# A change to a kernel

A Trainium2 kernel in raw Bass. Each change is traced through the code before it is run; then its result is given, and at the end why.

## The inputs

From the reference program:

~~~python
D_MODEL = 2048
BATCH = 1
SEQ = 256
DEPTH = 1
DEC_BATCH = 8
DEC_SEQ = 8
PAST_LEN = 2048
PAGE_SIZE = 128
RWKV_WIDTH = D_MODEL // 2
HEAD_DIM = 64
N_HEADS = RWKV_WIDTH // HEAD_DIM
POOL_WIDTH = D_MODEL // 2
POOL_WINDOWS = (2, 4, 8, 16)
N_POOL_GROUPS = len(POOL_WINDOWS)
POOL_GROUP = POOL_WIDTH // N_POOL_GROUPS
POOL_BUF = max(POOL_WINDOWS) - 1
PLE_DIM = 256
DECAY_RANK = max(32, int(round(1.8 * D_MODEL ** 0.5 / 32)) * 32)
AAA_RANK = max(32, int(round(1.8 * D_MODEL ** 0.5 / 32)) * 32)
MV_RANK = max(32, int(round(1.3 * D_MODEL ** 0.5 / 32)) * 32)
N_BRANCH = 2
IN_COLS = 4 * RWKV_WIDTH + 2 * POOL_WIDTH + N_BRANCH * D_MODEL
RMS_EPS = 1e-6
GN_EPS = 64e-5
DECAY_SCALE = 0.606531
kernel_name = "rwkv7_pool_gated_hybrid_step"
_drawn_inputs = setup_inputs
def setup_inputs(seed: int = 0) -> dict:
    key = jax.random.key(seed)
    ks = iter(jax.random.split(key, 48))
    nrm = lambda shape, s: jax.random.normal(next(ks), shape, jnp.float32) * s
    uni = lambda shape: jax.random.uniform(next(ks), shape, jnp.float32)
    L, R, P, D = DEPTH, RWKV_WIDTH, POOL_WIDTH, D_MODEL
    return {
        "x_prompt": nrm((BATCH, SEQ, D), 1.0),
        "x_sample": nrm((DEC_BATCH, DEC_SEQ, D), 1.0),
        "state_wkv": nrm((L, DEC_BATCH, N_HEADS, HEAD_DIM, HEAD_DIM), 0.3),
        "state_shift": nrm((L, DEC_BATCH, D), 1.0),
        "state_pool": nrm((L, DEC_BATCH, POOL_BUF, P), 1.0),
        "p_prompt": nrm((L, BATCH, SEQ, PLE_DIM), 1.0),
        "p_sample": nrm((L, DEC_BATCH, DEC_SEQ, PLE_DIM), 1.0),
        "norm_pre": 1.0 + nrm((L, D), 0.05),
        "norm_post": 1.0 + nrm((L, D), 0.05),
        "w_in": nrm((L, D, IN_COLS), D ** -0.5),
        "mu_rkv": uni((L, 3, R)),
        "mu_lora": uni((L, 3, D)),
        "w0": nrm((L, R), 1.0),
        "w1": nrm((L, D, DECAY_RANK), D ** -0.5),
        "w2": nrm((L, DECAY_RANK, R), 0.5 * DECAY_RANK ** -0.5),
        "a0": nrm((L, R), 0.1),
        "a1": nrm((L, D, AAA_RANK), D ** -0.5),
        "a2": nrm((L, AAA_RANK, R), 0.5 * AAA_RANK ** -0.5),
        "v0": nrm((L - 1, R), 0.1),
        "v1": nrm((L - 1, D, MV_RANK), D ** -0.5),
        "v2": nrm((L - 1, MV_RANK, R), 0.5 * MV_RANK ** -0.5),
        "k_k": 0.85 + nrm((L, R), 0.05),
        "k_a": 1.0 + nrm((L, R), 0.05),
        "r_k": nrm((L, R), 0.1),
        "ln_w": 1.0 + nrm((L, R), 0.05),
        "ln_b": nrm((L, R), 0.01),
        "pool_w": nrm((L, N_POOL_GROUPS, POOL_GROUP, POOL_GROUP), POOL_GROUP ** -0.5),
        "pool_scale": 1.0 + nrm((L, P), 0.05),
        "w_branch": nrm((L, N_BRANCH, R, D), R ** -0.5),
        "w_out": nrm((L, D, D), D ** -0.5),
        "w_ple": nrm((L, PLE_DIM, D), PLE_DIM ** -0.5),
        "w_ple_gate": nrm((L, D, D), D ** -0.5),
    }
def setup_inputs(seed=0):
    import zlib
    import numpy as np
    out = dict(_drawn_inputs(seed))
    spreads = {}
    factors = {'k_k': 19.081, 'ln_b': 21.841, 'pool_scale': 2.856, 'ln_w': 4.417}
    for name, (base, spread) in spreads.items():
        noise = np.random.default_rng([zlib.crc32(name.encode()), seed]).standard_normal(out[name].shape)
        drawn = base * np.exp(spread * noise) if base else spread * noise
        out[name] = __import__('jax').numpy.asarray(drawn.astype(out[name].dtype))
    for name, factor in factors.items():
        out[name] = (out[name] * factor).astype(out[name].dtype)
    return out
~~~

## The kernel

This version passes the check below. Parts that the changes do not touch are left out, as marked.

~~~python
from contextlib import ExitStack
import numpy as np
import concourse.bass as bass
from concourse import mybir
F32 = mybir.dt.float32
F32R = mybir.dt.float32r
BF16 = mybir.dt.bfloat16
ALU = mybir.AluOpType
ACT = mybir.ActivationFunctionType
ds = bass.ds
P = 128
D = 2048
KT = D // P
R = 1024
PAIRS = R // P
HD = 64
TP = 256
NB = 8
TB = 8
# ... lines 20 to 25 stand in the diff
PLE = 256
EMB = 8
BUF = 15
WINDOWS = (2, 4, 8, 16)
PGROUP = R // len(WINDOWS)
DECAY = 0.606531
RMS_EPS = 1e-6
GN_EPS = 64e-5
ROUNDS = 2
LEVELS = 4
# ... lines 36 to 62 left out
def _columns(table, *widths):
    at = 0
    for name, width in widths:
        table[name] = (at, at + width)
        at += width
    return at
N_CF = _columns(CF, ("ident", P), ("istk", HD), ("ones2", P), ("mean2", P), ("meand", P), ("segment", T),
                ("batch", NB), ("eps", 2), ("count", 4 * 16))
N_CM = _columns(CM, ("quads", T), ("incl", T), ("strict", 2 * T), ("lower", 2 * T), ("level", LEVELS * T))
def shape_constants():
    f = np.zeros((P, N_CF), np.float32)
    p = np.arange(P)
    head, row = p // HD, p % HD
# ... lines 76 to 79 left out
    put(CF, f, "istk", (row[:, None] == np.arange(HD)[None]))
    same = head[:, None] == head[None]
    put(CF, f, "ones2", same * 1.0)
    put(CF, f, "mean2", same / HD)
# ... lines 84 to 102 left out
    def diagonal(x):
        x = np.broadcast_to(x, (P, G, C))[:, :, None, :] & (head[:, None, None, None] == np.arange(2)[None, None, :, None])
# ... lines 105 to 108 left out
def build(nc, x_prompt, x_sample, state_wkv, state_shift, state_pool, p_prompt, p_sample, norm_pre, norm_post,
# ... lines 110 to 112 left out
    with ExitStack() as ctx:
        base = (nc.sbuf_base + 31) // 32 * 32
        used = {}
        def at(word, name, shape, dt=F32):
            size = int(np.prod(shape[1:])) * (2 if dt == BF16 else 4)
            used[name] = (word, word + (size + 3) // 4)
            return nc.alloc_sbuf_tensor_at(name, list(shape), dt, offset=base + 4 * word)
        class Region:
            def __init__(self, start):
                self.next = start
            def take(self, name, shape, dt=F32):
                t = at(self.next, name, shape, dt)
                self.next = (used[name][1] + 7) // 8 * 8
                return t
# ... lines 127 to 142 left out
        r1 = Region(arena)
# ... lines 144 to 155 left out
        dh = at(used["xt"][0], "dh", [P, KT * T])
        ht = r0.take("ht", [P, 2, D])
        xw = at(used["ht"][0], "xw", [P, 4, T])
# ... lines 159 to 163 left out
        lw1 = at(ya_start, "lw1", [P, KT, RANK])
        la1 = at(used["lw1"][1], "la1", [P, KT, RANK])
        aBD = r1.take("aBD", [P, G, 2, C])
        bBD = r1.take("bBD", [P, G, 2, C])
        kBD = r1.take("kBD", [P, G, 2, C])
        vBD = r1.take("vBD", [P, G, 2, C])
        ABD = r1.take("ABD", [P, G, 2, C])
        AKBD = r1.take("AKBD", [P, G, 2, C])
        YBD = r1.take("YBD", [P, G, 2, C])
        BtBD = r1.take("BtBD", [P, G, 2, C])
        KtBD = r1.take("KtBD", [P, G, 2, C])
        VtBD = r1.take("VtBD", [P, G, 2, C])
# ... lines 176 to 182 stand in the diff
        aS = r1.take("aS", [P, T])
        sg = r1.take("sg", [P, T])
        cl = r1.take("cl", [P, T])
        rn = r1.take("rn", [P, T])
        pd = r1.take("pd", [P, T])
        pi = r1.take("pi", [P, T])
        kf = r1.take("kf", [P, T])
        bv = r1.take("bv", [P, T])
        kkn = r1.take("kkn", [P, T])
# ... lines 192 to 197 left out
        Vs = r1.take("Vs", [P, G, C])
        Us = r1.take("Us", [P, G, C])
        Ss = r1.take("Ss", [P, G, C])
        Sd = r1.take("Sd", [P, C])
        RHS = r1.take("RHS", [P, 2, C])
        Zs = r1.take("Zs", [P, 2, C])
        tail4 = r1.take("tail4", [P, 2, 2, C])
        tails = r1.take("tails", [P, 2, C])
        xpB = at(used["sq"][0], "xpB", [P, NB, C])
# ... lines 207 to 213 stand in the diff
        uS = r1.take("uS", [P, 8, T])
        r2 = Region(used["gS"][1])
        gt = r2.take("gt", [P, 4, T])
        ue = r2.take("ue", [P, 2, EXT])
        win_a = r2.take("win_a", [P, 2, EXT])
        win_b = r2.take("win_b", [P, 2, EXT])
        spt = r2.take("spt", [NB * BUF, R])
        utok = at(used["spt"][0], "utok", [NB * TB + BUF, R])
        pw = r2.take("pw", [P, 8, PGROUP])
        head = r2.take("head", [P, 2, 16])
# ... lines 224 to 227 left out
        gsig = at(used["ybl"][0], "gsig", [P, 8 * T])
        ue1 = at(used["ybh"][0], "ue1", [P, 2, EXT])
        ue2 = at((used["ue1"][1] + 7) // 8 * 8, "ue2", [P, 2, EXT])
        assert used["ue2"][1] <= used["ybh"][1]
        ues = (ue, ue1, ue2, ue)
        ytmp = at(used["t1"][0], "ytmp", [P, 2, T])
        mh = at(ya_start, "mh", [P, KT * T], F32R)
        r3 = Region(used["gt"][1])
        ml = r3.take("ml", [P, KT * T], F32R)
        ga = r3.take("ga", [P, 2, T])
        assert r3.next <= used["yah"][0] and r2.next <= used["uS"][0]
        r4 = Region(used["uS"][0])
        gb = r4.take("gb", [P, 2, T])
        sacc = r4.take("sacc", [P, T])
        mm_ = at(used["t1"][0], "mm", [P, 2, T])
        xT = at(used["yah"][0], "xT", [P, KT * T])
        o2 = at(used["ybh"][0], "o2", [P, KT * T])
# ... lines 245 to 249 left out
        emb = at(used["ml"][0], "emb", [P, EMB, T])
        wple0 = r4.take("wple0", [P, EMB - 2, 2 * P])
        assert r5.next <= used["gt"][1]
        g3 = ga
        ytk = at(ya_start, "ytk", [P, 2, 3 * P])
        xt2 = at(used["hh"][0], "xt2", [P, 3, D])
        pt = at(used["xt2"][1], "pt", [P, 3, PLE])
        x1h = at(used["hh"][0], "x1h", [P, KT * T], F32R)
        x1l = at(used["hl"][0], "x1l", [P, KT * T], F32R)
        end = max(b for _, b in used.values())
        room = (nc.sbuf_usable_end if not callable(nc.sbuf_usable_end) else nc.sbuf_usable_end())
        assert base + 4 * end <= room, (base + 4 * end, room)
        assert used["S0n"][0] >= used["xw"][1] and used["S0n"][1] <= used["hT"][0]
        assert used["pt"][1] <= used["hl"][1] and used["la1"][1] <= used["gp"][1]
        acc = [ctx.enter_context(nc.psum_tensor(f"acc{i}", [P, 512], F32)) for i in range(2)]
        B01, B23, B45 = [ctx.enter_context(nc.psum_tensor(f"wide{i}", [P, 1024], F32)) for i in range(3)]
# ... lines 266 to 274 stand in the diff
            sbd_ready ubd_ready end_ps o_ps o_ready send_ps dev_ready dsq_ready var_ps sd_done y_done yah_ready gsil_ready
            gsig_ready yb_ready gates_ready yb_done utok_ps sb_ready m_ready mh_ready so_ready xT_ps pT_ps emb_done sacc_ready ssq_ps srt
            x1h_ready g3_ready yt_ps par_ready chain h_rows h_split hl_done kk_ps kk_rn rk_ready kkn_ready rh_ready rk_ps
            bv_ready score_ps ark_ready t_ps t_ready m_ps rhs_ps rhs_ready u_ps u_ready
            s_ps xpb_ready mean_ps mixed pyb_ps ybl_ready mb_ready ml_ready o2_ready x1l_ready g3m yo_ready raw0 raw1
            raw2 raw3 dve_step waits""".split():
            sems[name] = ctx.enter_context(nc.semaphore(name))
        s = sems
        def cfs(name):
            a, b = CF[name]
# ... lines 285 to 289 left out
        def half(q):
            return slice(HD * q, HD * q + HD)
# ... lines 292 to 305 left out
        def _(sp):
            def load(view, k0, col, count, j, free=True):
# ... lines 308 to 311 left out
                sp.dma_start(wraw[:, slot, :].rearrange("p (k n) -> p k n", k=KC),
                             view[:, k0:k0 + KC, ds(col, P)]).then_inc(s[f"raw{slot}"], 16)
# ... lines 314 to 356 left out
        def _(pool):
            gp_ = nc.gpsimd
            def wait_alone(name, value):
                pool.wait_ge(s[name], value)
                pool.sem_inc(s["waits"], 1)
            pool.wait_ge(s["x_in1"], 16)
            pool.dma_start(cm[:, :], const_m).then_inc(s["map_in"], 16)
            pool.dma_start(lw1[:, :, :], w1[0].rearrange("(k p) n -> p k n", p=P)).then_inc(s["map_in"], 16)
            pool.dma_start(la1[:, :, :], a1[0].rearrange("(k p) n -> p k n", p=P)).then_inc(s["map_in"], 16)
            gp_.memset(zsh[:, 0:1], 0.0).then_inc(s["filled"], 1)
            def pair_params(q):
                gp_.tensor_copy(cur_p[:, :], par[:, :].rearrange("p (n q) -> p n q", q=PAIRS)[:, :, ds(q, 1)]
                                .rearrange("p n q -> p (n q)")).then_inc(s["cur_p_ready"], 1)
            def pair_loads(q):
# ... lines 371 to 390 stand in the diff
                src = hlastT[:, P * n:P * (n + 1)]
                pool.dma_start(shift_prompt[0, 0].rearrange("(k p) -> k p", p=P)[8 * n:8 * n + 8, :],
                               src[0:8, :]).then_inc(s["rows_out"], 16)
                for k in range(8):
                    pool.dma_start(shift_sample[0, :, P * (8 * n + k):P * (8 * n + k + 1)],
                                   src[8 + NB * k:8 + NB * (k + 1), :]).then_inc(s["rows_out"], 16)
# ... lines 397 to 406 stand in the diff
                wait_alone("cur_m_ready", r + 1)
                wait_alone("acc_free", r * TILES_STEP + (ACC_STEP + TILES_STEP))
                for h in range(2):
                    gp_.tensor_copy(vBD[half(h), :, h, :], grp(vS)[half(h)]).then_inc(s["vbd_ready"], 1)
                wait_alone("vbd_ready", r * 2 + 2)
                wait_alone("a_ready", r + 1)
                gp_.tensor_scalar(kf[:, :], aS[:, :], cur_m[:, K_A:K_A + 1], cur_m[:, OM_KA:OM_KA + 1],
                                  ALU.mult, ALU.add).then_inc(s["kf_ready"], 1)
                wait_alone("kf_ready", r * 2 + 1)
                gp_.tensor_tensor(kf[:, :], kf[:, :], kS[:, :], ALU.mult).then_inc(s["kf_ready"], 1)
                wait_alone("sg_ready", r + 1)
                gp_.tensor_tensor(sg[:, :], sg[:, :], gS[:, :], ALU.mult).then_inc(s["sgs_ready"], 1)
                wait_alone("exp_ready", r * 3 + 3)
                gp_.tensor_tensor(aS[:, :], aS[:, :], pi[:, :], ALU.mult).then_inc(s["api_ready"], 1)
                wait_alone("api_ready", r + 1)
                pl = pd[:, TP:T].rearrange("p (b t) -> p b t", t=TB)[:, :, TB - 1:TB]
                gp_.tensor_tensor(zr[:, :, 2 * TB:2 * TB + C], istk.unsqueeze(1).to_broadcast([P, NB, C]),
                                  pl.to_broadcast([P, NB, C]), ALU.mult).then_inc(s["dpl_ready"], 1)
                wait_alone("dpl_ready", r + 1)
                for h in range(2):
                    gp_.tensor_tensor(kBD[half(h), :, h, :], grp(kf)[half(h)], grp(pi)[half(h)],
                                      ALU.mult).then_inc(s["kbd_ready"], 1)
                wait_alone("kbd_ready", r * 2 + 2)
            def mix_sample(r):
                wait_alone("bbd_ready", r * 2 + 2)
                pl = pd[:, TP:T].rearrange("p (b t) -> p b t", t=TB)[:, :, TB - 1:TB]
                for n, t in enumerate((bBD, kBD)):
                    gp_.tensor_tensor(tail4[:, n].rearrange("p h (b t) -> p h b t", t=TB),
                                      t[:, G - 1].rearrange("p h (b t) -> p h b t", t=TB),
                                      pl.unsqueeze(1).to_broadcast([P, 2, NB, TB]), ALU.mult).then_inc(s["tail_ready"], 1)
            def mix_out(r):
                wait_alone("tails_ready", r * 2 + 2)
                bm = cfs("batch").unsqueeze(2).to_broadcast([P, NB, C])
                gp_.tensor_tensor(xpK[:, :, :], tails[:, 1, :].unsqueeze(1).to_broadcast([P, NB, C]), bm,
                                  ALU.mult).then_inc(s["xpk_ready"], 1)
                wait_alone("end_ready", r + 1)
                for h in range(2):
                    pool.dma_start(wkv_prompt[0, 0][ds(r * 2 + h, 1)].rearrange("h i j -> (h i) j"),
                                   eo[half(h), half(h)]).then_inc(s["eout"], 16)
                wait_alone("send_ready", r + 1)
                for h in range(2):
                    pool.dma_start(wkv_sample[0].rearrange("b h i j -> i b h j")[:, :, ds(r * 2 + h, 1), :]
                                   .rearrange("i b h j -> i b (h j)"), so[half(h), :, :]).then_inc(s["sout"], 16)
                wait_alone("eout", r * 32 + 32)
                wait_alone("sout", r * 32 + 32)
            with pool.Fori(1, PAIRS) as q:
                r = q - 1
                wait_alone("acc_free", q * TILES_STEP + ACC_STEP)
                pair_params(q)
# ... lines 456 to 462 stand in the diff
            mix(PAIRS - 1)
            mix_sample(PAIRS - 1)
            mix_out(PAIRS - 1)
            pool.wait_ge(s["y_done"], PAIRS)
            pool.dma_start(spt[:, :], state_pool[0].rearrange("b t c -> (b t) c")).then_inc(s["pool_in"], 16)
            for t in ues[0:3]:
                gp_.memset(t[:, :, 0:BUF], 0.0).then_inc(s["filled"], 1)
            def halo_tokens(g):
                u = uS[:, 2 * g:2 * g + 2, :]
                gp_.tensor_copy(ues[g][:, :, BUF:BUF + TP], u[:, :, 0:TP]).then_inc(s["filled"], 1)
                gp_.tensor_copy(ues[g][:, :, BUF + TP:EXT].rearrange("p k (b t) -> p k b t", b=NB)[:, :, :, BUF:BUF + TB],
                                u[:, :, TP:T].rearrange("p k (b t) -> p k b t", b=NB)).then_inc(s["filled"], 1)
# ... lines 475 to 477 left out
            pool.dma_start(pool_sample[0, :, 0:BUF - TB, :], state_pool[0, :, TB:BUF, :]).then_inc(s["rows_out"], 16)
# ... lines 479 to 481 left out
            gp_.tensor_tensor(yal[:, :], yf[:, :], yah[:, :].bitcast(F32), ALU.subtract).then_inc(s["yal_ready"], 1)
            pool.wait_ge(s["gsig_ready"], 1)
            gp_.tensor_tensor(gp[:, :, :].rearrange("p k t -> p (k t)"), gp[:, :, :].rearrange("p k t -> p (k t)"),
                              gsig[:, :], ALU.mult).then_inc(s["gsil_ready"], 1)
            pool.wait_ge(s["utok_ev"], 2)
            pool.dma_start(pool_prompt[0, 0], utok[0:BUF, :]).then_inc(s["rows_out"], 16)
            for b in range(NB):
                pool.dma_start(pool_sample[0, b, BUF - TB:BUF, :],
                               utok[BUF + TB * b:BUF + TB * (b + 1), :]).then_inc(s["rows_out"], 16)
            for m in range(8):
                pool.wait_ge(s["yb_done"], m + 1)
                gp_.tensor_tensor(ybl[:, m * T:(m + 1) * T], ytmp[:, m % 2, :], ybh[:, m * T:(m + 1) * T].bitcast(F32),
                                  ALU.subtract).then_inc(s["ybl_ready"], 1)
            pool.wait_ge(s["rows_out"], 16 * (18 + 1 + 1 + NB))
            pool.wait_ge(s["chunk_used"], BASE_OUT)
            pool.dma_start(xt2[:, 0, :], x_prompt[0, 0:P, :]).then_inc(s["x2_in"], 16)
            pool.dma_start(xt2[:, 1, :], x_prompt[0, P:TP, :]).then_inc(s["x2_in"], 16)
            pool.dma_start(xt2[0:NB * TB, 2, :], x_sample.rearrange("b t d -> (b t) d")).then_inc(s["x2_in"], 16)
            pool.dma_start(pt[:, 0, :], p_prompt[0, 0, 0:P, :]).then_inc(s["x2_in"], 16)
            pool.dma_start(pt[:, 1, :], p_prompt[0, 0, P:TP, :]).then_inc(s["x2_in"], 16)
            pool.dma_start(pt[0:NB * TB, 2, :], p_sample[0].rearrange("b t d -> (b t) d")).then_inc(s["x2_in"], 16)
# ... lines 503 to 506 left out
            for k in range(KT):
                pool.wait_ge(s["xT_ready"], k + 1)
                pool.wait_ge(s["x1a"], k + 1)
                gp_.tensor_tensor(xT[:, T * k:T * (k + 1)], xT[:, T * k:T * (k + 1)], o2[:, T * k:T * (k + 1)],
                                  ALU.add).then_inc(s["x1b"], 1)
            def store(n, m):
                wait_alone("ytk_ready", n * 4 + 2 * m + 2)
                col = n * (2 * P) + m * P
                pool.dma_start(y_prompt[0].rearrange("(a p) d -> p a d", p=P)[:, :, ds(col, P)],
                               ytk[:, m, 0:2 * P].rearrange("p (a n) -> p a n", a=2)).then_inc(s[f"y_out{m}"], 16)
                pool.dma_start(y_sample.rearrange("b t d -> (b t) d")[:, ds(col, P)],
# ... lines 518 to 525 left out
            with pool.Fori(EMB // 2, KT // 2 - 1) as n:
                for m in range(2):
                    wait_alone("ple_ps", n * 2 + m + 1)
                    pool.dma_start(wple[:, m, :].rearrange("p (k n) -> p k n", k=2),
                                   wple_v[:, :, ds(n * (2 * P) + (m + 2) * P, P)]).then_inc(s[f"wple_in{m}"], 16)
# ... lines 531 to 536 left out
        def _(act):
            A = nc.scalar
            def split_hi(count, j, rounds):
                slot = j % SLOTS
                act.wait_ge(s[f"raw{slot}"], rounds * 16 + 16)
                if not (isinstance(count, int) and count + j < SLOTS):
                    act.wait_ge(s["chunk_used"], count + j - (SLOTS - 1))
                A.copy(wh[:, slot, :], wraw[:, slot, :]).then_inc(s["hi_ready"], 1)
# ... lines 545 to 547 left out
            def evac_mixed(mu, bank, used_chunks, last):
                act.wait_ge(s["chunk_used"], used_chunks)
                act.wait_ge(s["acc_free"], last)
                act.wait_ge(s["cur_p_ready"], mu[1])
# ... lines 552 to 567 left out
            A.copy(ht[NB * TB:NB * TB + NB, 0, :], xt[NB * TB:NB * TB + NB, 2, :]).then_inc(s["act_start"], 1)
            for c in range(4):
                act.wait_ge(s["hT_done"], 8 + 2 * (c + 1))
                A.copy(hh[:, 4 * c * TS:4 * (c + 1) * TS], hT[:, 4 * c * TS:4 * (c + 1) * TS]).then_inc(s["hh_done"], 1)
            act.wait_ge(s["dh_done"], 4)
            act.wait_ge(s["last_ps"], 2)
            A.copy(hlastT[:, 0:P], B[4][0:72, 0:P]).then_inc(s["last_done"], 1)
            A.copy(hlastT[:, P:2 * P], B[5][0:72, 0:P]).then_inc(s["last_done"], 1)
# ... lines 576 to 579 left out
            for j in range(CH_FIRST):
                if j + AHEAD >= SLOTS:
                    ahead(0, 0, j)
                if j % 2 == 1 and j < 7:
                    n = j // 2
                    act.wait_ge(s["chunk_used"], 2 * n + 2)
                    if n:
                        act.wait_ge(s["acc_free"], n)
                    act.wait_ge(s["cur_p_ready"], 1)
                    act.wait_ge(s["filled"], 1)
# ... lines 590 to 593 left out
                    A.mul(zb[:, :, 1:TB], bank[:, TP:T].rearrange("p (b t) -> p b t", t=TB)[:, :, 0:TB - 1], m)
                    A.mul(zb[:, :, 0], bank[:, T:TS], m).then_inc(s["zsh_ready"], 1)
            act.wait_ge(s["xw_used"], 2 * KT)
            A.activation(t1[:, :], B[0][0:RANK, 0:T], ACT.Tanh).then_inc(s["act_start"], 1)
            A.copy(la[:, :], B[1][0:RANK, 0:T]).then_inc(s["act_start"], 1)
            def mix(r, q):
                def go(j):
                    ahead(q * CH_STEP + BASE_STEP, q * (CH_STEP // SLOTS) + BASE_STEP // SLOTS, j)
                def out(n):
                    tile_out(q, n)
# ... lines 604 to 611 stand in the diff
                A.activation(sg[:, :], gS[:, :], ACT.Sigmoid).then_inc(s["sg_ready"], 1)
                act.wait_ge(s["kk_max"], r + 1)
                A.activation(rn[:, :], rn[:, :], ACT.Sqrt).then_inc(s["kk_norm"], 1)
                act.wait_ge(s["cum_ready"], r + 1)
                A.activation(pi[:, :], cl[:, :], ACT.Exp, scale=DECAY).then_inc(s["exp_ready"], 1)
                A.activation(pd[:, :], cl[:, :], ACT.Exp, scale=-DECAY).then_inc(s["exp_ready"], 1)
                act.wait_ge(s["cumx_ready"], r + 1)
                A.activation(pm[:, :], pm[:, :], ACT.Exp, scale=-DECAY).then_inc(s["exp_ready"], 1)
                go(1)
                act.wait_ge(s["vt_ps"], r + 1)
                A.copy(VtBD[:, :, :, :].rearrange("p g h c -> p (g h c)"), B45[:, 0:2 * T])
                for h in range(2):
                    A.copy(Vs[half(h)], B45[half(h), 0:2 * T].rearrange("p (g h c) -> p g h c", g=G, h=2)[:, :, h, :]
                           ).then_inc(s["vs_ready"], 1)
                act.wait_ge(s["ah_ready"], r + 1)
                for h in range(2):
                    A.copy(aBD[half(h), :, h, :], ar[half(h), 0, :].rearrange("p (g c) -> p g c", g=G))
                act.wait_ge(s["bh_ready"], r + 1)
                for h in range(2):
                    A.copy(bBD[half(h), :, h, :], grp(bU)[half(h)]).then_inc(s["bbd_ready"], 1)
                go(2)
                out(0)
# ... lines 634 to 640 stand in the diff
                go(3)
                act.wait_ge(s["bt_ps"], r + 1)
                A.copy(BtBD[:, :, :, :].rearrange("p g h c -> p (g h c)"), B45[:, 0:2 * T])
                act.wait_ge(s["kt_ps"], r + 1)
                A.copy(KtBD[:, :, :, :].rearrange("p g h c -> p (g h c)"), B23[:, 0:2 * T])
                go(4)
                out(1)
                for n in range(1, LEVELS):
                    go(4 + n)
# ... lines 650 to 652 left out
                for h in range(2):
                    A.copy(YBD[half(h), :, h, :], Y[half(h)]).then_inc(s["ybd_ready"], 1)
                act.wait_ge(s["tail_ps"], r + 1)
                for h in range(2):
                    A.copy(tails[half(h)], B[5][half(h), 0:4 * C].rearrange("p (n h c) -> p n h c", n=2, h=2)[:, :, h, :]
                           ).then_inc(s["tails_ready"], 1)
# ... lines 659 to 665 left out
                for h in range(2):
                    A.copy(UBD[half(h), :, h, :], Us[half(h)]).then_inc(s["ubd_ready"], 1)
                act.wait_ge(s["s_ready"], r * GP + GP)
                for h in range(2):
                    A.copy(SBD[half(h), 0:GP - 1, h, :], Ss[half(h), 0:GP - 1, :]).then_inc(s["sbd_ready"], 1)
                for h in range(2):
                    A.copy(EndBD[half(h), h, :], Ss[half(h), GP - 1, :]).then_inc(s["endbd_ready"], 1)
                go(10)
                act.wait_ge(s["o_ps"], r + 1)
                A.copy(O_s[:, :], B[4][:, 0:T]).then_inc(s["o_ready"], 1)
                act.wait_ge(s["end_ps"], r + 1)
                A.copy(eo[:, :], B[0][:, 0:P]).then_inc(s["end_ready"], 1)
# ... lines 678 to 687 left out
            def high_y(m):
                act.wait_ge(s["yb_ready"], m + 1)
                A.copy(ybh[:, m * T:(m + 1) * T], ytmp[:, m % 2, :]).then_inc(s["yb_done"], 1)
            early(0)
            act.wait_ge(s["y_done"], PAIRS)
            A.copy(yah[:, :], yf[:, :]).then_inc(s["yah_ready"], 1)
            act.wait_ge(s["acc_free"], ACC_ALL)
# ... lines 695 to 700 left out
            for j in range(2, 10):
                if j % 2 == 0:
                    g = j // 2 - 1
                    act.wait_ge(s["chunk_used"], BASE_EARLY + j)
                    A.activation(gt[:, g, :], acc[g % 2][:, 0:T], ACT.Sigmoid).then_inc(s["gates_ready"], 1)
                early(j)
                if j == 3:
                    act.wait_ge(s["utok_ps"], 4)
                    for n in range(2):
                        A.copy(utok[:, 512 * n:512 * (n + 1)], B[4 + n][0:NB * TB + BUF, :]).then_inc(s["utok_ev"], 1)
# ... lines 711 to 717 left out
            for i in range(EARLY):
# ... lines 719 to 721 left out
                A.copy(mh[:, T * i:T * (i + 1)], mm_[:, i % 2, :]).then_inc(s["mh_ready"], 1)
            with act.Fori(EARLY // 2, KT // 2) as n:
                for m in range(2):
                    i = n * 2 + m
                    bank = [acc[0], acc[1]] if m == 0 else [B[2], B[3]]
                    for j in range(CH_MERGE):
                        ahead(n * (2 * CH_MERGE) + BASE_MERGE, n * (2 * CH_MERGE // SLOTS) + BASE_MERGE // SLOTS,
                              CH_MERGE * m + j)
                        if j == 2:
                            act.wait_ge(s["chunk_used"], i * CH_MERGE + BASE_MERGE + 2)
                            A.activation(ga[:, m, :], bank[0][:, 0:T], ACT.Sigmoid)
                        if j == 4:
                            act.wait_ge(s["chunk_used"], i * CH_MERGE + BASE_MERGE + 4)
                            A.activation(gb[:, m, :], bank[1][:, 0:T], ACT.Sigmoid).then_inc(s["sb_ready"], 1)
                    act.wait_ge(s["m_ready"], i + 1)
                    A.copy(mh[:, ds(n * (2 * T) + m * T, T)], mm_[:, m, :]).then_inc(s["mh_ready"], 1)
            def square_tile(n, m):
# ... lines 739 to 741 left out
                act.wait_ge(s["chunk_used"], i * 2 + (BASE_OUT + 2))
# ... lines 743 to 745 left out
            for k in range(KT):
                act.wait_ge(s["xT_ps"], k + 1)
                A.copy(xT[:, T * k:T * (k + 1)], B[k % 4][:, 0:T]).then_inc(s["xT_ready"], 1)
            for k in range(2):
                act.wait_ge(s["pT_ps"], k + 1)
                A.copy(pT[:, k, :], B[4 + k][:, 0:T]).then_inc(s["xT_ready"], 1)
# ... lines 752 to 759 left out
            for k in range(KT):
                if k < EMB:
                    act.wait_ge(s["ple_ps"], k + 1)
                    A.copy(emb[:, k, :], B[k % 4][:, 0:T]).then_inc(s["emb_done"], 1)
                act.wait_ge(s["x1b"], k + 1)
                A.copy(x1h[:, T * k:T * (k + 1)], xT[:, T * k:T * (k + 1)]).then_inc(s["x1h_ready"], 1)
            def gate_tile(n, m, last=False):
# ... lines 767 to 770 left out
                act.wait_ge(s["chunk_used"], i * 2 + (BASE_GATE + 2))
                A.activation(g3[:, m, :], acc[m][:, 0:T], ACT.Sigmoid).then_inc(s["g3_ready"], 1)
            def token_tile(i, m, stored=None):
# ... lines 774 to 776 left out
                A.copy(ytk[:, m, 0:2 * P], B[2 + m][:, 0:2 * P]).then_inc(s["ytk_ready"], 1)
                A.copy(ytk[0:NB * TB, m, 2 * P:3 * P], B[2 + m][0:NB * TB, 2 * P:3 * P]).then_inc(s["ytk_ready"], 1)
# ... lines 779 to 797 left out
        def _(dve):
# ... lines 799 to 806 left out
            def tile_out(q, n):
# ... lines 808 to 811 left out
                dve.wait_ge(s["chunk_used"], used_chunks)
                bank = acc[n % 2][:, 0:T]
                if n < 3 and not (isinstance(q, int) and q == PAIRS):
                    dve.wait_ge(s["zsh_ready"], q * 3 + n + 1)
                    V.scalar_tensor_tensor((kS, rS, vS)[n][:, :], bank, cur_p[:, (OM_K, OM_R, OM_V)[n]:(OM_K, OM_R, OM_V)[n] + 1],
                                           zsh[:, :], ALU.mult, ALU.add).then_inc(s["acc_free"], 1)
                elif n < 4:
                    V.tensor_copy((kS, rS, vS, gS)[n][:, :], bank).then_inc(s["acc_free"], 1)
                else:
                    t = (uS, gp)[n - 4][:, :, :].rearrange("p k t -> p (k t)")
                    where = slice(T * (q - 1), T * q) if isinstance(q, int) else ds(q * T - T, T)
                    V.tensor_copy(t[:, where], bank).then_inc(s["acc_free"], 1)
            dve.wait_ge(s["par_ready"], 2)
            V.tensor_copy(par[:, 0:NROW * PAIRS], B[4][:, 0:NROW * PAIRS]).then_inc(s["par_done"], 1)
            V.tensor_copy(par2[:, :], B[5][:, 0:NPAR2]).then_inc(s["par_done"], 1)
            dve.wait_ge(s["par_done"], 2)
            V.tensor_scalar(par[:, OM_R * PAIRS:(OM_V + 1) * PAIRS], par[:, 0:3 * PAIRS], -1.0, 1.0,
                            ALU.mult, ALU.add).then_inc(s["par_done"], 1)
            V.tensor_scalar(par[:, OM_KA * PAIRS:(OM_KA + 1) * PAIRS], par[:, K_A * PAIRS:(K_A + 1) * PAIRS], -1.0, 1.0,
                            ALU.mult, ALU.add).then_inc(s["par_done"], 1)
# ... lines 832 to 853 left out
            dve.wait_ge(s["par_done"], 4)
# ... lines 855 to 881 left out
            for j in range(CH_FIRST):
                if j + AHEAD >= SLOTS:
                    ahead(0, j)
                for k in MAP_TILES[j]:
                    for m, mu in enumerate((MUW, MUA)):
                        n = 2 * k + m
                        if n >= 4:
                            dve.wait_ge(s["xw_used"], n - 3)
                        V.scalar_tensor_tensor(xw[:, n % 4, :], dhv[:, k, :], par2[:, mu + k:mu + k + 1], hTv[:, k, 0:T],
                                               ALU.mult, ALU.add).then_inc(s["xw_ready"], 1)
                if j % 2 == 1:
                    tile_out(0, j // 2)
            def mix(r, q):
                def go(j):
                    ahead(q * CH_STEP + BASE_STEP, j)
# ... lines 897 to 902 stand in the diff
                V.tensor_tensor_scan(cl[:, :], cfs("segment"), pm[:, :], 0.0, ALU.mult, ALU.add).then_inc(s["cum_ready"], 1)
                dve.wait_ge(s["cum_ready"], r + 1)
                V.tensor_tensor(pm[:, :], cl[:, :], pm[:, :], ALU.subtract).then_inc(s["cumx_ready"], 1)
                dve.wait_ge(s["kk_norm"], r + 1)
                V.reciprocal(rn[:, :], rn[:, :]).then_inc(s["kk_rn"], 1)
                dve.wait_ge(s["cur_m_ready"], r + 1)
                dve.wait_ge(s["kf_ready"], r * 2 + 2)
                V.scalar_tensor_tensor(sq[:, :], rS[:, :], cur_m[:, R_K:R_K + 1], kf[:, :], ALU.mult, ALU.mult
                                       ).then_inc(s["rk_ready"], 1)
# ... lines 912 to 955 left out
                def turned(n):
                    gs = G if n < SMALL else GP
                    dve.wait_ge(s["y_ready"], r * (LEVELS + ROUNDS + 1) + (ROUNDS + n + 1))
                    for h in range(2):
                        V.transpose(XBD[half(h), 0:gs, h, :], Y[half(h), 0:gs, :]).then_inc(s["x_ready"], 1)
# ... lines 961 to 992 left out
                    if g in (1, 3):
                        go(8 + g // 2)
                    if g == 2:
                        out(3)
                dve.wait_ge(s["tails_ready"], r * 2 + 2)
                V.tensor_tensor(xpB[:, :, :], tails[:, 0, :].unsqueeze(1).to_broadcast([P, NB, C]),
                                cfs("batch").unsqueeze(2).to_broadcast([P, NB, C]), ALU.mult).then_inc(s["xpb_ready"], 1)
                go(10)
                out(4)
# ... lines 1002 to 1008 stand in the diff
                dve.wait_ge(s["sd_done"], r + 1)
                V.reciprocal(sd[:, :], sd[:, :]).then_inc(s["dve_step"], 1)
                dve.wait_ge(s["dve_step"], r * 6 + 4)
                V.scalar_tensor_tensor(dO[:, :], dO[:, :], cur_m[:, LN_W:LN_W + 1], sd[:, :], ALU.mult, ALU.mult).then_inc(s["dve_step"], 1)
                dve.wait_ge(s["dve_step"], r * 6 + 5)
                V.scalar_tensor_tensor(dO[:, :], dO[:, :], cur_m[:, LN_B:LN_B + 1], bv[:, :], ALU.add, ALU.add).then_inc(s["dve_step"], 1)
                dve.wait_ge(s["dve_step"], r * 6 + 6)
# ... lines 1016 to 1021 stand in the diff
            def early(*js):
                for j in js:
                    ahead(BASE_EARLY, j)
            E = EXT
            count = cfs("count").rearrange("p (g t) -> p g t", t=16)
            steps = 3
            def window(g):
                nonlocal steps
                w = WINDOWS[g]
                u = uS[:, 2 * g:2 * g + 2, :]
                samples = ues[g][:, :, BUF + TP:E].rearrange("p k (b t) -> p k b t", b=NB)
                dve.wait_ge(s["filled"], 12 + 2 * g + 2)
# ... lines 1034 to 1046 left out
                V.tensor_tensor(head[:, :, :], src[:, :, BUF:BUF + 16],
# ... lines 1048 to 1050 left out
                V.tensor_tensor(u[:, :, 0:16], head[:, :, :], u[:, :, 0:16], ALU.subtract).then_inc(s["mixed"], 1)
# ... lines 1052 to 1083 left out
            dve.wait_ge(s["rows_out"], 16 * (18 + 1 + 1 + NB))
# ... lines 1085 to 1087 left out
            def early_merge(i):
                dve.wait_ge(s["chunk_used"], BASE_EARLY + 2 * EARLY + EARLY + i + 1)
# ... lines 1090 to 1104 left out
            with dve.Fori(EARLY // 2, KT // 2) as n:
                for m in range(2):
# ... lines 1107 to 1110 left out
                    dve.wait_ge(s["chunk_used"], i * CH_MERGE + (BASE_MERGE + 6))
# ... lines 1112 to 1117 left out
                    V.tensor_tensor(ml[:, ds(n * (2 * T) + m * T, T)], mm_[:, m, :],
                                    mh[:, ds(n * (2 * T) + m * T, T)].bitcast(F32), ALU.subtract).then_inc(s["ml_ready"], 1)
            def out_tile(n, m, first=False):
# ... lines 1121 to 1124 left out
                V.tensor_tensor(o2[:, ds(n * (2 * T) + m * T, T)], acc[m][:, 0:T],
                                par2[:, ds(n * 2 + (NPOST + m), 1)].to_broadcast([P, T]), ALU.mult).then_inc(s["o2_ready"], 1)
# ... lines 1127 to 1150 left out
            def gate_tile(n, m, early=False, last=False):
# ... lines 1152 to 1156 left out
                if early:
                    e = emb[:, :, :].rearrange("p k t -> p (k t)")[:, ds(n * (2 * T) + m * T, T)]
# ... lines 1159 to 1163 left out
                V.tensor_tensor(yo[:, m, :], g3[:, m, :], xT[:, ds(n * (2 * T) + m * T, T)], ALU.add).then_inc(s["yo_ready"], 1)
# ... lines 1165 to 1174 left out
        def _(pe):
# ... lines 1176 to 1181 left out
            def chunk(count, j, out, hi, lo, pitch, width, k0, first, last, part=None):
                slot = j % SLOTS
                ks = range(KC) if part is None else part
                for k in ks:
# ... lines 1186 to 1190 left out
                    if k == KC - 1:
                        mm.then_inc(s["chunk_used"], 1)
            def transpose(out, in_):
                rows = in_.shape[0]
                return M.transpose(out, in_, ident[0:rows, 0:rows])
# ... lines 1196 to 1211 left out
            class Stream:
                def __init__(self, q):
                    self.q, self.at = q, 0
                def advance(self, n):
                    q = self.q
                    first = isinstance(q, int) and q == 0
                    for _ in range(n):
                        tile, kt = self.at // KT, self.at % KT
                        if kt == 0 and not (first and tile < 2):
                            pe.wait_ge(s["acc_free"], tile - 1 if first else q * TILES_STEP + (ACC_STEP + tile - 1))
# ... lines 1222 to 1224 left out
                        self.at += 1
# ... lines 1226 to 1232 left out
            pe.wait_ge(s["par_done"], 4)
# ... lines 1234 to 1237 left out
            for j in range(1, CH_FIRST):
                if j > 1:
                    first.advance(KC)
                for n in [2 * k + m for k in MAP_TILES[j] for m in range(2)]:
                    k = n // 2
                    pe.wait_ge(s["xw_ready"], n + 1)
                    M.matmul(B[n % 2][0:RANK, 0:T], (lw1, la1)[n % 2][:, k, :], xw[:, n % 4, :],
                             start=k == 0, stop=k == KT - 1).then_inc(s["xw_used"], 1)
            AFTER = dict(maps=13, key_norm=6, values=4, bonus=9, scores=3, keys=3, product=3,
# ... lines 1247 to 1257 stand in the diff
                M.matmul(B[1][:, 0:T], la2[:, :], la[:, :], start=True, stop=True).then_inc(s["lora2_ps"], 1)
                st.advance(AFTER["maps"])
# ... lines 1260 to 1266 stand in the diff
                last.then_inc(s["vt_ps"], 1)
                st.advance(AFTER["values"])
                pe.wait_ge(s["rk_ready"], r + 1)
                M.matmul(B[3][:, 0:T], ones2, sq[:, :], start=True, stop=True).then_inc(s["rk_ps"], 1)
                st.advance(AFTER["bonus"])
# ... lines 1272 to 1277 stand in the diff
                pe.wait_ge(s["bbd_ready"], r * 2 + 2)
                pe.wait_ge(s["kbd_ready"], r * 2 + 2)
                for g in range(G):
                    last = M.matmul(B01[:, P * g:P * (g + 1)].rearrange("p (a c) -> p a c", a=2), flat(bBD, g),
                                    ar[:, :, tok(g)], start=True, stop=True)
                last.then_inc(s["score_ps"], 1)
                pe.wait_ge(s["bv_ready"], r + 1)
                for g in range(G):
                    last = M.matmul(B23[:, P * g:P * (g + 1)].rearrange("p (a c) -> p a c", a=2), flat(kBD, g),
# ... lines 1287 to 1289 left out
                for g in range(G):
                    last = M.matmul(B[4][:, tok(g)], flat(aBD, g), bU[:, tok(g)], start=True, stop=True)
# ... lines 1292 to 1294 left out
                for g in range(G):
                    last = transpose(B45[:, P * g:P * (g + 1)], flat(bBD, g))
                last.then_inc(s["bt_ps"], 1)
                st.advance(AFTER["keys"])
                for g in range(G):
                    last = transpose(B23[:, P * g:P * (g + 1)], flat(kBD, g))
# ... lines 1301 to 1327 left out
                for g in range(GP):
                    M.matmul(B[2][:, 0:C], flat(AKBD, g), Vs[:, g, :], start=True, stop=g == 0)
                    if g == 0:
                        M.matmul(B[2][:, C:2 * C], flat(AKBD, G - 1), Vs[:, G - 1, :], start=True, stop=False)
                        last = M.matmul(B[2][:, C:2 * C], ZaBD[:, :, :].rearrange("p h c -> p (h c)"), istk, start=False, stop=True)
                    else:
                        pe.wait_ge(s["s_ready"], r * GP + g)
                        last = M.matmul(B[2][:, 0:C], flat(aBD, g), Ss[:, g - 1, :], start=False, stop=True)
# ... lines 1336 to 1340 left out
                    last = M.matmul(B[3][:, 0:C], flat(YBD, g), RHS[:, 0, :], start=True, stop=True)
                    if g == 0:
                        last = M.matmul(B[3][:, C:2 * C], flat(YBD, G - 1), RHS[:, 1, :], start=True, stop=True)
# ... lines 1344 to 1362 left out
                transpose(B[0][:, 0:P], EndBD[:, :, :].rearrange("p h c -> p (h c)")).then_inc(s["end_ps"], 1)
                for name in ("xpb_ready", "xpk_ready"):
# ... lines 1365 to 1373 left out
                st.advance(TILES_STEP * KT - st.at)
# ... lines 1375 to 1377 left out
            def last_rows():
                pe.wait_ge(s["acc_free"], ACC_ALL)
# ... lines 1380 to 1399 left out
            pe.wait_ge(s["acc_free"], ACC_ALL - 1)
# ... lines 1401 to 1403 left out
            pe.wait_ge(s["pool_in"], 16)
# ... lines 1405 to 1412 left out
            pe.wait_ge(s["yal_ready"], 1)
# ... lines 1414 to 1420 left out
            pe.wait_ge(s["utok_ev"], 2)
# ... lines 1422 to 1450 left out
            pe.wait_ge(s["x2_in"], 96)
# ... lines 1452 to 1457 left out
            pe.wait_ge(s["x2_in"], 96)
# ... lines 1459 to 1518 left out
OUTS = [((1, TP, D), "float32"), ((NB, TB, D), "float32"), ((1, 1, 16, HD, HD), "float32"), ((1, 1, D), "float32"),
        ((1, 1, BUF, R), "float32"), ((1, NB, 16, HD, HD), "float32"), ((1, NB, D), "float32"), ((1, NB, BUF, R), "float32")]
INS = ["x_prompt", "x_sample", "state_wkv", "state_shift", "state_pool", "p_prompt", "p_sample", "norm_pre", "norm_post",
# ... lines 1522 to 1538 left out
~~~

## The check

Each version is built for the chip and then run in the instruction-level simulator with its race detector on. The run must end, and the outputs must be finite and agree with the reference within bounds. A version can fail by a data race, a semaphore race, a deadlock, NaN or inf, wrong values, a read of memory that it has not written, or a refusal by the build. The simulator fills memory that was never written with NaN and refuses most reads of bytes that still belong to an earlier tile.

## Change 1, to the kernel above

~~~diff
--- before.py
+++ after.py
@@ -20,6 +20,7 @@
 T = TP + NB * TB
 TS = T + NB
 C = 64
+BLK = 32
 G = T // C
 GP = TP // C
 RANK = 96
@@ -176,7 +177,8 @@
         ZaBD = r1.take("ZaBD", [P, 2, C])
         EndBD = r1.take("EndBD", [P, 2, C])
         S0T = r1.take("S0T", [P, NB, P])
-        S0n = r1.take("S0n", [P, NB, P])
+        S0n = r1.take("S0n", [P, NB, C])
+        S0D = r1.take("S0D", [P, NB, C])
         UBD, SBD, XBD = bBD, kBD, vBD
         sq = r1.take("sq", [P, T])
         pm = r1.take("pm", [P, T])
@@ -207,7 +209,6 @@
         xpK = r1.take("xpK", [P, NB, C])
         so = r1.take("so", [P, NB, C])
         zr = at(used["Y"][0], "zr", [P, NB, 2 * TB + C])
-        S0D = at(used["S0T"][0], "S0D", [P, NB, C])
         assert used["zr"][1] <= used["Tm"][1]
         eo = r1.take("eo", [P, P])
         O_s, dO, dsq, sd = cl, pd, pi, kf
@@ -266,9 +267,9 @@
         B = [w[:, 512 * i:512 * (i + 1)] for w in (B01, B23, B45) for i in range(2)]
         sems = {}
         for name in """y_out0 y_out1 wple_in0 wple_in1 lo_ready x_in0 x_in1 x_in2 eout sout const_in rows_in map_in filled
-            last_done rows_out cur_p_ready lw2_in s0_in par_done xw_ready xw_used cur_m_ready acc_free vbd_ready
+            last_done rows_out cur_p_ready lw2_in s0_in s0d_ready par_done xw_ready xw_used cur_m_ready acc_free vbd_ready
             a_ready kf_ready sg_ready sgs_ready exp_ready api_ready kbd_ready bbd_ready tail_ready dpl_ready
-            tails_ready xpk_ready end_ready send_ready lora2_ps s0_ps yal_ready pool_in utok_ev chunk_used x2_in
+            tails_ready xpk_ready end_ready send_ready lora2_ps yal_ready pool_in utok_ev chunk_used x2_in
             xT_ready x1a x1b ytk_ready ple_ps hi_ready zsh_ready hT_ps x_stat hT_done hh_done dh_done last_ps act_start
             s0t_ready ksq_ready decay_in kk_max kk_norm cum_ready cumx_ready ah_ready bh_ready z_ps zabd_ready vt_ps
             vs_ready bt_ps y_ready ybd_ready x_ready kt_ps tail_ps s_ready sd_ready endbd_ready
@@ -371,20 +372,20 @@
                 pool.dma_start(lw2[:, :], w2[0][:, ds(q * P, P)]).then_inc(s["lw2_in"], 16)
                 pool.dma_start(la2[:, :], a2[0][:, ds(q * P, P)]).then_inc(s["lw2_in"], 16)
                 for h in range(2):
-                    pool.dma_start(S0n[half(h), :, half(h)],
-                                   state_wkv[0].rearrange("b h i j -> i b h j")[:, :, ds(q * 2 + h, 1), :]
-                                   .rearrange("i b h j -> i b (h j)")).then_inc(s["s0_in"], 16)
+                    head = state_wkv[0].rearrange("b h i j -> i b h j")[:, :, ds(q * 2 + h, 1), :].rearrange("i b h j -> i b (h j)")
+                    for jb in range(2):
+                        for ib in range(2):
+                            pool.dma_start(S0n[HD * h + BLK * jb:HD * h + BLK * (jb + 1), :, BLK * ib:BLK * (ib + 1)],
+                                           head[BLK * ib:BLK * (ib + 1), :, BLK * jb:BLK * (jb + 1)]).then_inc(s["s0_in"], 16)
             pool.wait_ge(s["par_done"], 4)
             pair_params(0)
             for j in range(SLOTS):
                 pool.wait_ge(s["hi_ready"], j + 1)
                 gp_.tensor_tensor(wl[:, j, :], wraw[:, j, :], wh[:, j, :].bitcast(F32), ALU.subtract).then_inc(s["lo_ready"], 1)
             pool.wait_ge(s["hT_ps"], 12)
-            gp_.memset(S0n[:], 0.0).then_inc(s["filled"], 1)
             pool.wait_ge(s["hh_done"], 4)
             gp_.tensor_tensor(hl[:, 12 * TS:16 * TS], hT[:, 12 * TS:16 * TS], hh[:, 12 * TS:16 * TS].bitcast(F32),
                               ALU.subtract).then_inc(s["hl_done"], 1)
-            pool.wait_ge(s["filled"], 2)
             pair_loads(0)
             pool.wait_ge(s["last_done"], 2)
             for n in range(2):
@@ -397,10 +398,10 @@
             pool.wait_ge(s["rows_out"], 16 * 18)
             pool.wait_ge(s["xw_ready"], 2 * KT)
             pool.wait_ge(s["xw_used"], 2 * KT)
-            blocks = (vBD, aBD, bBD, kBD, YBD, ZaBD, EndBD)
+            blocks = (vBD, aBD, bBD, kBD, YBD, ZaBD, EndBD, S0T)
             for t in blocks:
                 gp_.memset(t[:], 0.0).then_inc(s["filled"], 1)
-            pool.wait_ge(s["filled"], 2 + len(blocks))
+            pool.wait_ge(s["filled"], 1 + len(blocks))
             def mix(r):
                 gp_.tensor_copy(cur_m[:, :], par[:, :].rearrange("p (n q) -> p n q", q=PAIRS)[:, :, ds(r, 1)]
                                 .rearrange("p n q -> p (n q)")).then_inc(s["cur_m_ready"], 1)
@@ -456,7 +457,7 @@
                 mix(r)
                 mix_sample(r)
                 wait_alone("lora2_ps", q)
-                wait_alone("s0_ps", q)
+                wait_alone("s0t_ready", q * 2)
                 pair_loads(q)
                 mix_out(r)
             pool.wait_ge(s["acc_free"], PAIRS * TILES_STEP + ACC_STEP)
@@ -604,8 +605,6 @@
                 go(0)
                 act.wait_ge(s["cur_m_ready"], r + 1)
                 A.activation(sq[:, :], kS[:, :], ACT.Square, scale=cur_m[:, K_K:K_K + 1]).then_inc(s["ksq_ready"], 1)
-                act.wait_ge(s["s0_ps"], r + 1)
-                A.copy(S0T[:, :, :].rearrange("p b c -> p (b c)"), B45[:, :]).then_inc(s["s0t_ready"], 1)
                 act.wait_ge(s["lora2_ps"], r + 1)
                 A.activation(pm[:, :], B[0][:, 0:T], ACT.Sigmoid, bias=cur_m[:, W0:W0 + 1]).then_inc(s["decay_in"], 1)
                 A.activation(aS[:, :], B[1][:, 0:T], ACT.Sigmoid, bias=cur_m[:, A0:A0 + 1]).then_inc(s["a_ready"], 1)
@@ -634,7 +633,7 @@
                 act.wait_ge(s["z_ps"], r + 1)
                 zp = B45.rearrange("p (b n) -> p b n", b=NB)
                 A.copy(Zs[:, 1, :].rearrange("p (b t) -> p b t", t=TB), zp[:, :, TB:2 * TB])
-                A.copy(S0D[:, :, :], zp[:, :, 2 * TB:2 * TB + C]).then_inc(s["s0t_ready"], 1)
+                A.copy(S0D[:, :, :], zp[:, :, 2 * TB:2 * TB + C]).then_inc(s["s0d_ready"], 1)
                 for h in range(2):
                     A.copy(ZaBD[half(h), h, :].rearrange("p (b t) -> p b t", t=TB), zp[half(h), :, 0:TB]
                            ).then_inc(s["zabd_ready"], 1)
@@ -897,6 +896,9 @@
                 def out(n):
                     tile_out(q, n)
                 go(0)
+                dve.wait_ge(s["s0_in"], r * 128 + 128)
+                for h in range(2):
+                    V.transpose(S0T[half(h), :, half(h)], S0n[half(h), :, :]).then_inc(s["s0t_ready"], 1)
                 dve.wait_ge(s["kk_ps"], r + 1)
                 V.tensor_scalar(rn[:, :], B[2][:, 0:T], 1e-24, None, ALU.max).then_inc(s["kk_max"], 1)
                 dve.wait_ge(s["decay_in"], r + 1)
@@ -1002,7 +1004,7 @@
                 dve.wait_ge(s["mean_ps"], r + 1)
                 V.tensor_tensor(dO[:, :], O_s[:, :], B[5][:, 0:T], ALU.subtract).then_inc(s["dev_ready"], 1)
                 dve.wait_ge(s["send_ps"], r + 1)
-                dve.wait_ge(s["s0t_ready"], r * 2 + 2)
+                dve.wait_ge(s["s0d_ready"], r + 1)
                 V.tensor_tensor(so[:, :, :].rearrange("p b c -> p (b c)"), B[3][:, :],
                                 S0D[:, :, :].rearrange("p b c -> p (b c)"), ALU.add).then_inc(s["send_ready"], 1)
                 go(11)
@@ -1016,6 +1018,7 @@
                 dve.wait_ge(s["sgs_ready"], r + 1)
                 V.tensor_tensor(yf[:, ds(r * T, T)], dO[:, :], sg[:, :], ALU.mult).then_inc(s["y_done"], 1)
                 out(5)
+            dve.wait_ge(s["filled"], 1 + 8)
             with dve.Fori(1, PAIRS) as q:
                 mix(q - 1, q)
             mix(PAIRS - 1, PAIRS)
@@ -1247,11 +1250,7 @@
                          update=2, chain_rhs=2, chain_u=2, chain_state=1, mean=4, chain_end=3, series=3)
             def mix(r, q):
                 st = Stream(q)
-                pe.wait_ge(s["s0_in"], r * 32 + 32)
                 pe.wait_ge(s["last_done"], 2)
-                for b in range(NB):
-                    last = transpose(B45[:, P * b:P * (b + 1)], S0n[:, b, :])
-                last.then_inc(s["s0_ps"], 1)
                 pe.wait_ge(s["lw2_in"], r * 32 + 32)
                 pe.wait_ge(s["act_start"], 3)
                 M.matmul(B[0][:, 0:T], lw2[:, :], t1[:, :], start=True, stop=True)
@@ -1260,7 +1259,6 @@
                 pe.wait_ge(s["ksq_ready"], r + 1)
                 M.matmul(B[2][:, 0:T], ones2, sq[:, :], start=True, stop=True).then_inc(s["kk_ps"], 1)
                 st.advance(AFTER["key_norm"])
-                pe.wait_ge(s["s0t_ready"], r * 2 + 1)
                 pe.wait_ge(s["vbd_ready"], r * 2 + 2)
                 for g in range(G):
                     last = transpose(B45[:, P * g:P * (g + 1)], flat(vBD, g))
@@ -1272,6 +1270,7 @@
                 pe.wait_ge(s["vs_ready"], r * 2 + 2)
                 pe.wait_ge(s["rh_ready"], r * 2 + 2)
                 pe.wait_ge(s["dpl_ready"], r + 1)
+                pe.wait_ge(s["s0t_ready"], r * 2 + 2)
                 for b in range(NB):
                     last = M.matmul(B45[:, P * b:P * b + 2 * TB + C], S0T[:, b, :], zr[:, b, :], start=True, stop=True)
                 last.then_inc(s["z_ps"], 1)
~~~

### Trace

1. The hunks, in order.
 - `BLK = 32` is added.
 - `S0n` shrinks from [P, NB, P] to [P, NB, C], and `S0D` gets its own [P, NB, C] right after it. The alias of `S0D` onto `S0T` goes.
 - Semaphore `s0d_ready` replaces `s0_ps` in the list.
 - `pair_loads` issues 8 block DMAs into `S0n` instead of 2. The memset of `S0n` and its `filled` wait go.
 - `S0T` joins `blocks`; the wait becomes `1 + len(blocks)`.
 - Pool waits on `s0t_ready` at `q * 2` instead of `s0_ps`.
 - ScalarE drops the copy B45 → `S0T`; its `S0D` copy now raises `s0d_ready`.
 - VectorE waits on `s0_in`, runs two `V.transpose` into `S0T`, waits `s0d_ready` before `so`, and waits `filled` 9 before its loop.
 - PE drops the `s0_in` wait, the 8 transposes into B45 and the `s0t_ready` r*2+1 wait; it waits `s0t_ready` r*2+2 before the z matmuls.

2. Space. Old `S0n` was 8·128 = 1024 words. New `S0n` is 512 words and `S0D` 512; 512 is a multiple of 8, so `take` leaves no gap. Everything after sits where it did. The assert `used["S0n"][1] <= used["hT"][0]` only gets looser, and the start is unchanged. No space question remains.

3. Are the values in `S0T` right? The DMA gives S0n[64h+32jb+a, b, 32ib+c] = head[32ib+a, b, 32jb+c], with head indexed [i, b, j]. The Trainium skill says the VectorE transpose turns independent 32×32 blocks and leaves each block in place. So the result at partition 64h+32jb+c, column 64h+32ib+a is head[32ib+a, b, 32jb+c], that is S0T[(h j), b, (h i)] = S[i, j]. Sample h=1, jb=1, ib=0, a=3, c=5: source i=3, j=37; it lands on partition 64+37, column 64+3. The old PE transpose of `S0n` [(h i), b, (h j)] gave the same layout. The block swap was done by the DMA addresses, so a block-only transpose is exactly what is needed.

4. Off-diagonal halves of `S0T`. The z matmul reads all of `S0T[:, b, :]`, while the transposes write only `[half(h), :, half(h)]`. The rest comes from the Pool memset, once. The printed lines show no other writer now: the ScalarE copy is removed and `S0D` no longer lies on it. So zeros persist over all 8 pairs, and `S0D`, formed with `istk`, keeps one head per partition half.

5. Operand legality. `V.transpose(S0T[half(h), :, half(h)], S0n[half(h), :, :])` is fp32 SBUF to SBUF, 64 partitions starting at 0 or 64, free shape [8, 64] with output step 128. Both dims are multiples of 32. The present `V.transpose(XBD[half(h), 0:gs, h, :], Y[half(h), 0:gs, :])` has the same partition spans, the same 64-long runs and the same 128 step. One input only, so the two-quadrant hang condition cannot arise from it. DMA destinations are [32, 8, 32] with partitions in dim 0 and 128-byte runs; sources match in shape.

6. `s0_in` counts. 2·2·2 = 8 DMAs of 16 give 128 per pair. VectorE at r=0 waits 128, at r=3 512, at r=7 1024. Can a later batch fill the count early? `pair_loads(q)` follows `wait_alone("s0t_ready", q * 2)`, which needs both transposes of r=q-1, which themselves waited for the whole earlier batch. Only one batch is ever in flight, and that wait also frees `S0n` before it is overwritten.

7. `filled` counts. zsh gives 1, eight blocks give 9, three `ues` memsets give 12. The old chain was 1 + 1 + 7 = 9, so `dve.wait_ge(s["filled"], 12 + 2 * g + 2)` still holds. Can VectorE's 9 be met without the `S0T` memset? Memsets 10 to 12 follow Pool's wait on `y_done` at PAIRS, which needs VectorE past its loop, so 9 requires all eight. ScalarE's wait at 1 comes from zsh, as before.

8. Earlier contents under `S0T` and `S0n`. `S0T` lies just ahead of `S0n`, so it may meet `ht` and `xw`. Its memset follows `hT_ps` 12, `xw_ready` 2*KT and `xw_used` 2*KT on Pool. The first `S0n` DMA sits after `hT_ps` 12 and `hh_done` 4, later than the removed memset that touched the same bytes. The first write of `S0D` is by ScalarE after `z_ps`, and its bytes lay inside the old `S0n`. PE's wait on `s0t_ready` puts that write after the Pool memsets too.

9. Reuse across pairs. Could the transposes of r+1 overwrite `S0T` while z of r reads it? ScalarE copies `S0D` after `z_ps`, raises `s0d_ready`, and VectorE in mix r waits `s0d_ready` r+1 before `so`; the next transposes come later on VectorE. Could ScalarE's `S0D` of r+1 beat VectorE's read for `so` of r? It needs `z_ps` r+2, hence `s0t_ready` of r+1, hence transposes that follow `so`; VectorE later waits through dependent steps after `so`, and its queue is strict FIFO. Ordered.

10. Removed PE waits and PSUM. B45's first write in a mix is now the vBD transpose, later on PE than the old S0 transposes. For r=0, `last_done` 2 is kept for B[4] and B[5]. The dropped `s0_in` wait leaves `lw2_in`, whose DMAs are issued in the same `pair_loads`. The dropped r*2+1 wait protected only the S0T copy out of B45, and `ksq_ready` still puts PE after ScalarE's O_s copy of the previous pair. B45 before z is guarded by `vs_ready`, which is kept.

11. After z, `B[4]` is written by the aBD·bU matmuls. The wait that holds it for ScalarE's zp reads is in lines left out (1287 to 1289 or nearby). `zabd_ready` is raised after the zp reads and is untouched. Any unseen wait on `s0t_ready` or `s0_ps` cannot be judged; the printed uses of both are all converted.

12. Deadlock. VectorE in mix r waits on `pair_loads(r)`, issued by Pool after `mix_sample(r-1)` and `lora2_ps`, none of which needs mix r. The first load precedes the loop. Pool's route to `filled` 9 needs `xw_ready` and `rows_out`, both from before VectorE's loop. PE waits on `s0t_ready` after values VectorE produces later in the same mix. No cycle.

13. Names. `head` in `pair_loads` is a local of that function, so the outer `head` buffer VectorE uses is untouched. `s0d_ready` is in the list.

14. Weighing. No fault was found in layout, counts, aliasing or ordering. The riskiest new access is the transposes into `S0T`, closed by `dve.wait_ge(s["filled"], 1 + 8)` for the memset and `s0d_ready` r+1 for the preceding z reads. What remains uncertain is a hidden guard in the left-out lines. The forecast is a pass.

Verdict before the run: it passes the check (chance of passing: 86 in 100).

### Result

The version passed the check. It also gave the right result on a Trainium2 chip.

## Why change 1 passed

A near version failed with a data race:

~~~text
RaceCondition: Single-core race (core 0)
WRITE(S0T_94) without proper synchronization with prior op WRITE(S0T_94) which is Pool instruction #51, but this WRITE is only synchronized with Pool instructions through #15.
Prior Instruction I-664 :  PL Memset out=[dt.float32@S0T_94_set:[[1024, 128], [1, 1024]]] mode=Const constant=0  update:S[filled]++1
Current Instruction I-2142 : DVE StreamTranspose wait:S[s0_in]>=R[DVE_tmp_2139] out=[dt.float32@S0T_94_set:[[1024, 64], [128, 8], [1, 64]]] in=[dt.float32@S0n_95_set:[[512, 64], [1, 512]]]  update:S[s0t_ready]++1
~~~

From that version to this one:

~~~diff
--- before.py
+++ after.py
@@ -1019,4 +1019,5 @@
                 V.tensor_tensor(yf[:, ds(r * T, T)], dO[:, :], sg[:, :], ALU.mult).then_inc(s["y_done"], 1)
                 out(5)
+            dve.wait_ge(s["filled"], 1 + 8)
             with dve.Fori(1, PAIRS) as q:
                 mix(q - 1, q)
~~~

`S0T` now has two writers on two engines: the Pool memset `gp_.memset(t[:], 0.0)` with `S0T` in `blocks`, and VectorE's `V.transpose(S0T[half(h), :, half(h)], S0n[half(h), :, :])`. The memset zeroes the whole tile, diagonal halves included, so it has to finish before the first transpose.

The transpose's wait `dve.wait_ge(s["s0_in"], r * 128 + 128)` cannot show that. Pool issues `pair_loads(0)`, which raises `s0_in`, before it reaches the memsets of `blocks`.

The line that orders them is `dve.wait_ge(s["filled"], 1 + 8)` before VectorE's loop. One increment comes from `zsh` and eight from `blocks`; the three `ues` memsets come only after `y_done` reaches `PAIRS`, so 9 means that all eight have completed.

The near version lacks just that line. Its message names the pair: the Pool memset I-664 (Pool instruction #51) and the DVE transpose I-2142, which waits on `s0_in` and is synchronized with Pool only through #15. The rule, that engines run in parallel and are ordered only by semaphores, is the Trainium skill's (The Big Picture). That the memset could wipe first-pair state on a chip is likely, and not run.

The trace in hindsight. The forecast was right. Step 7 decided it: it asked whether 9 can be met without the `S0T` memset, and recounted 1 + 8 with 12 only after the three `ues` memsets; step 14 named that same line as the one that closes the riskiest access. The near version's message confirms the pair.



Step 11 rested on left-out lines for the guard on `B[4]` after the z matmuls. The passing run reports no fault there, but does not show which line protects it. The run also agrees with the block layout of step 3 and the order of reuse in step 9, and the chip's right result supports the layout as well.

To carry over. When a buffer gains a one-time memset on one engine and a new writer on another, check that some wait of the new writer covers the memset, since a DMA semaphore from loads issued before the memset says nothing about it.
